# Two-layer network with four gated sequence mixers and a squared-ReLU MLP

A Trainium2 kernel in Tile, and a series of changes to it. Each change is traced through the code, then its result is given.

The kernel runs `L = 2` layers over 256 positions and 1024 channels: four mixers, gates that combine them, and an MLP that squares its ReLU. Engine calls are not issued at once. `Plan.note` records each one with its rank, its tiles and the earlier operations it must follow because their regions overlap, and `emit` later picks ready operations by rank and then by index. Projection weights arrive by DMA in half blocks, are split into a high and a low F32R part by ScalarE and VectorE, and are multiplied as three products that accumulate in one-bank PSUM tiles. Buffers of each tag in `TAGS` and `PSUM_TAGS` are reused by successive `Tile` objects, and the layer beneath turns the emitted order into semaphore waits.

## The inputs

The reference program's inputs, by name, type and shape:

~~~text
x: float32 [1, 256, 1024]
positions: int32 [1, 256]
attn_norm_g: float32 [2, 1024]
w_in: float32 [2, 1024, 8932]
rwkv_mu: float32 [2, 1696]
rwkv_w0: float32 [2, 512]
rwkv_w2: float32 [2, 32, 512]
rwkv_a0: float32 [2, 512]
rwkv_a2: float32 [2, 32, 512]
rwkv_g2: float32 [2, 96, 512]
rwkv_k_k: float32 [2, 512]
rwkv_k_a: float32 [2, 512]
rwkv_r_k: float32 [2, 512]
rwkv_ln_g: float32 [2, 512]
rwkv_ln_b: float32 [2, 512]
pool_w: float32 [2, 4, 128, 128]
pool_scale: float32 [2, 512]
ret_gn_g: float32 [2, 512]
gate_b: float32 [2, 4, 1024]
w_branch: float32 [2, 4, 512, 1024]
w_out: float32 [2, 1024, 1024]
mlp_norm_g: float32 [2, 1024]
mlp_up: float32 [2, 1024, 4096]
mlp_down: float32 [2, 4096, 1024]
final_norm_g: float32 [1024]
~~~

## The kernel

This version passes the check below. Parts that the changes do not touch are left out, as marked.

~~~python
import heapq
from collections import namedtuple
from contextlib import ExitStack, contextmanager
import numpy as np
import concourse.bass as bass
import concourse.tile as tile
from concourse import mybir
from concourse._compat import with_exitstack
F32 = mybir.dt.float32
F32R = mybir.dt.float32r
I32 = mybir.dt.int32
AF = mybir.ActivationFunctionType
ALU = mybir.AluOpType
AX = mybir.AxisListType.X
ADD, SUB, MUL, MAX, MIN = ALU.add, ALU.subtract, ALU.mult, ALU.max, ALU.min
P = 128
L = 2
D = 1024
S = 256
KD = D // P
NT = S // P
W = 512
CH = 64
NCH = S // CH
NP = 4
NB = NP
BS = 16
TOP, CHAIN, SPLIT, EVAC, NORM, SIDE_A, SIDE_D, SIDE_C, SQUARE, GEMM = 5, 4.2, 4, 4, 3.5, 3.2, 4.1, 2.4, 2, 1
RAW = 4
WARM = 2
TOPK = 64
EXPM05 = float(np.exp(-0.5))
BIG = 1.0e30
A_Q, A_K, A_V, A_QI, A_KI, A_WI = 0, 512, 640, 768, 1024, 1088
B_R, B_WD, B_K, B_V, B_AD, B_GD = 1092, 1604, 1636, 2148, 2660, 2692
C_0 = 2788
D_Q, D_K, D_V, D_G = 3300, 3556, 3812, 4324
G_0 = 4836
VG1, VG2, VMUR, VMUK, VMUV, VW0, VA0, VKK, VKA, VRK, VLG, VLB, VPS, VGN, VMY, VMX, VGB, VGF = (
    0, 8, 16, 20, 24, 28, 32, 36, 40, 44, 48, 52, 56, 60, 64, 65, 66, 98)
NV = 106
def block_names():
    n = ["yx"]
    for p in range(0, NP, 2):
        n += [f"rk{p}", f"vv{p}", f"rk{p + 1}"]
    n += ["drq", "drk", "rv0", "rv1", "rg0", "rg1", "akv", "aq0", "aq1", "aqi", "c0", "c1"]
    for i in (3, 2, 0, 1):
        for ch in range(2):
            n += [f"g{i}{2 * ch}", f"g{i}{2 * ch + 1}", f"b{i}{ch}"]
    n += [f"o{c}" for c in range(4)]
    for q in range(8):
        n += [f"u{2 * q}", f"u{2 * q + 1}", f"d{q}0", f"d{q}1"]
    return n
NAMES = block_names()
BLK = 2048
OFFS = {_n: _i * P * BLK for _i, _n in enumerate(NAMES)}
LAYER_W = len(NAMES) * P * BLK
def const_table():
    cols, at, off = [], {}, 0
    def put(name, a):
        nonlocal off
        a = np.ascontiguousarray(a, dtype=np.float64).reshape(P, -1)
        at[name] = (off, a.shape[1])
        off += a.shape[1]
        cols.append(a)
    p = np.arange(P)
    put("ident", np.eye(P))
    put("one", np.ones((P, 1)))
    put("sel", (p[:, None] // 64 == np.arange(2)[None, :]))
    f_att = np.power(np.float32(500000.0), -np.arange(0, 16, 2, dtype=np.float32) / np.float32(16))
    r = p % 64
    put("fA", np.where(r < 8, -1.0, 1.0) * np.where(r < 16, f_att[r % 8], 0.0))
    f_ret = np.float32(1.0) / np.power(np.float32(10000.0), np.linspace(0.0, 1.0, 16, dtype=np.float32))
    r = p % 32
    put("fD", np.where(r < 16, -1.0, 1.0) * f_ret[r % 16])
    put("ysc", np.where(p < 96, 0.5, 1.0))
    put("g_al", np.where(p < 96, 0.5, 0.0))
    t = np.arange(64)
    row = (p % 64)[:, None]
    put("gmask", np.concatenate([row < t[None, :], row <= t[None, :]], 1))
    put("scan", np.broadcast_to((np.arange(S) % CH != 0)[None, :], (P, S)))
    put("m2", (p[:, None] % 32) // 16 == np.arange(2)[None, :])
    put("d2", (p[:, None] % 64) // 32 == np.arange(2)[None, :])
    put("off", t[None, :] // 16 > row // 16)
    put("offT", t[None, :] // 16 < row // 16)
    put("bones", p[:, None] // 64 == p[None, :] // 64)
    put("caus", np.where(np.arange(S)[None, :] <= 128 + p[:, None], 0.0, -BIG))
    lg = np.log(1.0 - 2.0 ** (-5.0 - np.arange(8)))
    put("tri", p[:, None] <= p[None, :])
    hd = np.arange(2)[None, :] * 4 + p[:, None] // 32
    put("qdec", np.exp((p + 1.0)[None, None, :] * lg[hd][:, :, None]))
    put("kdec", np.exp((-p - 1.0)[None, None, :] * lg[hd][:, :, None]) * 32.0 ** -0.5)
    put("cdec", np.exp(128.0 * lg[hd]))
    win = 2.0 ** (1 + np.arange(4))
    ic = 1.0 / np.minimum(np.arange(1, 17)[None, :], win[:, None])
    put("ic", np.broadcast_to(ic[None], (P, 4, 16)))
    return np.concatenate(cols, 1).astype(np.float32), at
CONST, CAT = const_table()
NCONST = CONST.shape[1]
EARLY = CAT["gmask"][0]
TAGS = {
    "w": (2 * BLK // 4, 3), "wr": (2 * BLK // 4, 4), "vec": (NV, 2), "dv": (72, 2), "lw": (2 * W, 1), "pw": (4 * P, 1),
    "h0": (2 * NP * S, 1), "h1": (2 * NP * S, 1), "o": (2 * NP * S, 1), "oB": (2 * NP * S, 1), "n8": (KD * S, 1), "qk": (8 * S, 1),
    "x8": (KD * S, 1),
    "s1": (S, 6), "d4": (4 * 272, 4), "a4": (4 * S, 2), "gt": (2 * S, 2), "n2": (2 * S, 2), "a1": (S, 2),
    "rb": (S, 1), "ms": (NT, 2), "sh": (S + 1, 2), "xsh": (S, 1), "y": (S, 1),
    "B2": (2 * S, 2), "Bv": (S, NP), "ar": (NB * NCH * 128, 1), "gg": (2 * NB * NCH * 128, 1),
    "pc": (NB * NCH, 1), "zz": (NB * NCH * 128, 1),
    "rn": (NT * 2, 2), "pp": (NCH * 65, 2), "bk": (NCH * 128, 1), "tt": (NB * NCH * 64, 1),
    "xs": (NB * 64, 1), "st_b": (16, 2), "st_d": (16, 2), "av": (NT * P, 1), "wi": (NT * 4, 1),
    "m8": (8, 2), "mx": (8, 4),
}
PSUM_TAGS = {"psg": 3, "psb": 2, "psd": 1, "psa": 2}
PRODUCTS = ((0, 0), (0, 1), (1, 0))
SWITCH = 0.12
TICK = 10.24 / 3
class View:
    def __init__(self, tile, ap, path=()):
        self.tile, self.ap, self.path = tile, ap, path
    @property
    def shape(self):
        return self.ap.shape
    def then(self, name, *args, **kw):
        return View(self.tile, getattr(self.ap, name)(*args, **kw), self.path + ((name, args, kw),))
    def __getitem__(self, key):
        return self.then("__getitem__", key)
    def rearrange(self, *args, **kw):
        return self.then("rearrange", *args, **kw)
    def bitcast(self, dtype):
        return self.then("bitcast", dtype)
    def unsqueeze(self, axis):
        return self.then("unsqueeze", axis)
    def to_broadcast(self, shape):
        return self.then("to_broadcast", shape)
    def real(self):
        ap = self.tile.buf
        for name, args, kw in self.path:
            ap = getattr(ap, name)(*args, **kw)
        return ap
class Tile:
    def __init__(self, pool):
        self.pool, self.n, self.buf, self.left, self.ends, self.seen = pool, None, None, 0, {}, []
    def part(self, shape, dtype=F32):
        v = View(self, self.pool.bufs[0])
        v = v[:, 0:int(np.prod(shape[1:]))]
        if dtype != F32:
            v = v.bitcast(dtype)
        if len(shape) == 2:
            return v
        ax = "abcdefg"[:len(shape) - 1]
        return v.rearrange(f"p ({' '.join(ax)}) -> p {' '.join(ax)}", **dict(zip(ax, shape[1:])))
class Buffers:
    def __init__(self, bufs):
        self.bufs, self.free, self.next, self.count, self.waits = bufs, [(b, {}) for b in bufs], 0, 0, []
    def new(self):
        return Tile(self)
Op = namedtuple("Op", "eng op call args kw time rank deps tiles size columns half shares hold")
class Plan:
    LAG = {
# ... lines 160 to 165 left out
    def __init__(self, nc):
        self.ops, self.masks, self.level, self.hold = [], {}, [GEMM], 0.0
        for name, real in (("pe", nc.tensor), ("act", nc.scalar), ("dve", nc.vector), ("pool", nc.gpsimd), ("sp", nc.sync)):
            setattr(self, name, Plan.Engine(self, name, real))
    class Engine:
        def __init__(self, plan, name, real):
            self.plan, self.name, self.real = plan, name, real
        def __getattr__(self, op):
            call = getattr(self.real, op)
            return lambda *args, **kw: self.plan.note(self.name, op, call, args, kw)
    @contextmanager
    def rank(self, level):
        self.level.append(max(level, self.level[-1]))
        yield
        self.level.pop()
    @contextmanager
    def after(self, us):
        self.hold = us
        yield
        self.hold = 0.0
    @staticmethod
    def columns(op, args):
        if op == "transpose":
            return 128
        n, k = args[2].ap.free_size(), args[1].ap.shape[0]
        return n * k / 128 * (1 if args[2].ap.dtype == F32R else 2.5)
    def region(self, ap):
        key = (ap.space, ap.offset, ap.ap)
        if key not in self.masks:
            onchip = ap.space == bass.MemoryType.SB
            p0 = ap.start_partition() if onchip else 0
            idx = np.array([ap.offset - (p0 * ap.ap[0][0] if onchip else 0)])
            for st, cnt in ap.ap[1:] if onchip else ap.ap:
                idx = (idx[:, None] + st * np.arange(cnt if st else 1)[None, :]).reshape(-1)
            bits = np.zeros(idx.max() + 1, np.uint8)
            bits[idx] = 1
            self.masks[key] = (p0, p0 + ap.shape[0] if onchip else 1, int.from_bytes(np.packbits(bits, bitorder="little").tobytes(), "little"))
        return self.masks[key]
    def time(self, eng, op, args, kw, n):
        if eng == "pe":
            if op == "transpose":
                return 0.1095
            st, mv = args[1].ap, args[2].ap
            n, m = mv.free_size(), st.free_size()
            if mv.dtype == F32R:
                return 0.0015 + n / 2290
            return max(0.027, (0.0045 + max(n, m if m > 64 else 0) / 600) / (4 if m <= 32 else 2 if m <= 64 else 1))
        src = [a.ap.free_size() for a in list(args)[1:] + [kw.get("in_")] if isinstance(a, View)]
        n = max([n] + src)
        if eng == "act":
            return 0.188 + n * 0.000645 + (0.13 if "accum_out" in kw else 0)
        if eng == "dve":
            if op == "tensor_scalar":
                return 0.07 + n * 0.00062
            return 0.07 + n * 0.00104 + (0.05 if op == "scalar_tensor_tensor" and n < 512 else 0)
        if eng == "pool":
            if ALU.pow in args:
                return 0.165 * n + 0.3
            base, each = {"memset": (0.04, 0.00085), "tensor_copy": (0.12, 0.0034), "tensor_scalar": (0.16, 0.00115)}.get(op, (0.14, 0.0021))
            return base + n * each
        return 0.45
    def note(self, eng, op, call, args, kw):
# ... lines 228 to 231 left out
        for v in views:
# ... lines 233 to 235 left out
            for e in v.tile.seen:
                i, w, q0, q1, k = e
                hit = q0 < p1 and p0 < q1 and (k & m)
                if i != me and hit and (w or writes or v.ap.space == bass.MemoryType.PSUM):
                    deps.add(i)
                if not (writes and i != me and p0 <= q0 and q1 <= p1 and not (k & ~m)):
                    kept.append(e)
            kept.append((me, writes, p0, p1, m))
            v.tile.seen = kept
        tiles = list({id(v.tile): v.tile for v in views}.values())
        for t in tiles:
            if t.n is None:
                t.n = t.pool.count
                t.pool.count += 1
            t.left += 1
        o = out.ap if isinstance(out, View) else out
        if eng == "sp":
            size = o.nbytes()
        else:
            size = o.free_size()
        shares = eng == "pool" and op != "memset" or eng == "dve" and sum(
            isinstance(a, View) and a.ap.space == bass.MemoryType.SB and a.ap.free_size() > 1 for a in args[1:]) > 1
        self.ops.append(Op(eng, op, call, args, kw, self.time(eng, op, args, kw, size), self.level[-1], deps, tiles, size,
                           self.columns(op, args) if eng == "pe" else 0,
                           eng == "pe" and op == "matmul" and args[2].ap.dtype == F32R, shares, self.hold))
    def emit(self):
        n = len(self.ops)
        left = [len(o.deps) for o in self.ops]
        users = [[] for _ in range(n)]
        for i, o in enumerate(self.ops):
# ... lines 266 to 295 left out
        while count < n:
            best = None
            for e in free:
                t = free[e]
                if not ready[e]:
                    if not waiting[e]:
                        continue
                    t = max(t, waiting[e][0][0])
                if best is None or t < best[0]:
                    best = (t, e)
            assert best, "no instruction can get its buffers"
            t, e = best
            while waiting[e] and waiting[e][0][0] <= t + 1e-9:
                i = heapq.heappop(waiting[e])[1]
                heapq.heappush(ready[e], (-self.ops[i].rank, i))
# ... lines 311 to 359 left out
def kernel_body(ctx: ExitStack, tc: tile.TileContext, x_in, pos_in, w_in, vec_in, lora_in,
# ... lines 361 to 364 left out
    sb = ctx.enter_context(tc.tile_pool(name="sb", bufs=1))
    dr = ctx.enter_context(tc.tile_pool(name="dr", bufs=1, space=bass.MemoryType.DRAM))
    ps_ = ctx.enter_context(tc.tile_pool(name="ps", bufs=1, space=bass.MemoryType.PSUM))
    def single(shape, name):
        n = int(np.prod(shape[1:]))
        return Buffers([sb.tile([P, n], F32, name=name)[:, :]]).new().part(shape)
    def scratch(shape, name):
        b = Buffers([dr.tile(shape, F32, name=name)[:, :]])
        return View(b.new(), b.bufs[0])
    bufs = {t: Buffers([sb.tile([P, n], F32, name=f"{t}_{i}")[:, :] for i in range(k)]) for t, (n, k) in TAGS.items()}
    for t, k in PSUM_TAGS.items():
        bufs[t] = Buffers([ps_.tile([P, 512], F32, name=f"{t}{i}")[:, :] for i in range(k)])
    def gps():
        return wtile([P, 512], "psg")
    def bps():
        return wtile([P, 512], "psb")
    def dps():
        return wtile([P, 512], "psd")
    def aps():
        return wtile([P, 512], "psa")
    def wtile(shape, tag, dtype=F32):
        return bufs[tag].new().part(shape, dtype)
    def s1():
        return wtile([P, S], "s1")
    def d4():
        return wtile([P, 4, 272], "d4")
    def a4():
        return wtile([P, 4, S], "a4")
    ct = single([P, NCONST], "ct")
    x = wtile([P, KD, S], "x8")
    v0 = wtile([P, NV], "vec")
    def load(l, name, b):
        o = l * LAYER_W + OFFS[name] + b * P * (BLK // 2)
        t = wtile([P, 2, BLK // 4], "w")
        with plan.rank(SPLIT):
            sp.dma_start(out=t, in_=w_in[o:o + P * (BLK // 2)].rearrange("(p h n) -> p h n", p=P, h=2))
        return t
    with plan.rank(TOP):
# ... lines 403 to 407 left out
        sp.dma_start(out=ct[:, 0:EARLY], in_=const_in[:, 0:EARLY])
    def cc(name):
        o, n = CAT[name]
        return ct[:, o:o + n]
# ... lines 412 to 446 left out
    def rope_tables():
# ... lines 448 to 458 left out
        for j, col in enumerate(("fA", "fD")):
            dve.tensor_scalar(ang[:, j, :], posf, cc(col), None, MUL)
        dve.tensor_scalar(n, ang, float(1.0 / two_pi), magic, MUL, ADD)
        dve.tensor_scalar(n, n, magic, None, SUB)
# ... lines 463 to 467 left out
        dve.tensor_tensor(rc, rc, n, ADD)
        dve.tensor_scalar(rc, rc, lim, -lim, MIN, MAX)
        act.activation(out=tab, in_=tab, func=AF.Sin)
        cs["A"], cs["D"] = tab[:, :, 0, :], tab[:, :, 1, :]
    def parts(l, name):
        for b in range(2):
            t = first if (l, name, b) == (0, NAMES[0], 0) else load(l, name, b)
            for q in range(2):
                hl = wtile([P, 2, BLK // 4], "wr", F32R)
                with plan.rank(SPLIT):
                    act.activation(out=hl[:, 0, :], in_=t[:, q, :], func=AF.Copy)
                    dve.tensor_tensor(hl[:, 1, :], t[:, q, :], hl[:, 0, :].bitcast(F32), SUB)
                yield b, q, (hl[:, 0, :], hl[:, 1, :])
    def gemm_t(l, name, xs):
        ps = gps().rearrange("p (j s) -> p j s", j=2)
        for j, q, hl in parts(l, name):
            wt = [h.rearrange("p (k c) -> p k c", k=4) for h in hl]
            for i, (a, b) in enumerate(PRODUCTS):
                for k in range(4):
                    kk = 4 * q + k
                    pe.matmul(ps[:, j, :], wt[a][:, k, :], xs[b][:, kk, :],
                              start=(kk == 0 and i == 0), stop=(kk == KD - 1 and i == 2))
        return ps
    def gemm_n(l, names, xs, pss=None, first=True, last=True):
        pss = pss or [gps() for _ in range(NT)]
        for m, name in enumerate(names):
            for b2, q, hl in parts(l, name):
                kk = 4 * m + 2 * b2 + q
                for i, (a, b) in enumerate(PRODUCTS):
                    for t in range(NT):
                        pe.matmul(pss[t], xs[b][:, kk, t * P:(t + 1) * P], hl[a],
                                  start=(first and kk == 0 and i == 0),
                                  stop=(last and kk == 4 * len(names) - 1 and i == 2))
        return pss
    def gemm_c(l, name, xs):
        for b, q, hl in parts(l, name):
            wt = [h.rearrange("p (k c) -> p k c", k=4) for h in hl]
            def into(ps, first=True, last=True):
                for i, (a, b_) in enumerate(PRODUCTS):
                    for k in range(4):
                        pe.matmul(ps, wt[a][:, k, :], xs[b_][:, k, :], start=(first and k == 0 and i == 0),
                                  stop=(last and k == 3 and i == 2))
            yield 2 * b + q, into
    def scaled(k, hi, lo, ps, sc):
        act.activation(out=hi, in_=ps, func=AF.Copy, scale=sc)
        dve.scalar_tensor_tensor(lo, ps, sc, hi.bitcast(F32), MUL, SUB)
    def copied2(hi, lo, src):
        act.activation(out=hi, in_=src, func=AF.Copy)
        dve.tensor_tensor(lo, src, hi.bitcast(F32), SUB)
    def sum_channels(ss, n, nn, sq):
        for t in range(NT):
            pe.matmul(ss[:, t:t + 1], sq[:, t * P:(t + 1) * P], cc("one"),
                      start=(n == 0 and t == 0), stop=(n == nn - 1 and t == 1))
    class Squares:
        def __init__(self, adder, soon=False):
            self.ss, self.adder, self.soon = dps()[:, 0:NT], adder, soon
        def tile(self, k):
            return wtile([P, 2, S], "gt") if k else a4()[:, 0:2, :]
        def add(self, k, sq):
            n, eng = sq.shape[1], self.adder
            if k == 0:
                self.sums = sq
            elif k < 6 or not self.soon:
                eng.tensor_tensor(self.sums[:, 0:n, :], self.sums[:, 0:n, :], sq, ADD)
            if k + n == (6 if self.soon else KD):
                eng.tensor_tensor(self.sums[:, 0, :], self.sums[:, 0, :], self.sums[:, 1, :], ADD)
                sum_channels(self.ss, 0, 3 if self.soon else 1, self.sums[:, 0, :])
            if k >= 6 and self.soon:
                for j in range(n):
                    sum_channels(self.ss, k - 5 + j, 3, sq[:, j, :])
    def inv_rms(ss):
        ms = wtile([P, NT], "ms")
        dve.tensor_scalar(ms, ss, 1.0 / D, 1e-5, MUL, ADD)
        pool.tensor_tensor(ms, ms, nhalf[:, 0:NT], ALU.pow)
        ps = dps()
        for t in range(NT):
            pe.transpose(ps[:, t * P:(t + 1) * P], ms[:, t:t + 1].to_broadcast([P, P]), ident)
        rb = wtile([P, S], "rb")
        act.activation(out=rb, in_=ps[:, 0:S], func=AF.Copy)
        return rb
    class Halves:
        def __init__(self, tiles, a):
            self.tiles, self.a = tiles, a
        def __getitem__(self, i):
            p, k, s = i
            if isinstance(k, slice):
                return self.tiles[k.start // 4][p, self.a, k.start % 4:k.start % 4 + k.stop - k.start, s]
            return self.tiles[k // 4][p, self.a, k % 4, s]
    def new_hT(tags=("h0", "h1")):
        t = [wtile([P, 2, NP, S], tag, F32R) for tag in tags]
        return Halves(t, 0), Halves(t, 1)
    def new_oT(tag="o"):
        t = wtile([P, 2, NP, S], tag, F32R)
        return t[:, 0], t[:, 1]
# ... lines 562 to 580 left out
    HALF = (slice(0, 64), slice(64, 128))
    x_d = scratch([P, KD * S], "x_d").rearrange("p (k s) -> p k s", k=KD)
    def shift(ps, mu, mu1, out_):
        a = wtile([P, S + 1], "sh")
        pool.memset(a[:, 0:1], 0.0)
        act.activation(out=a[:, 1:S + 1], in_=ps, func=AF.Copy, scale=mu)
        dve.scalar_tensor_tensor(out_, ps, mu1, a[:, 0:S], MUL, ADD)
# ... lines 588 to 590 left out
        def product(name):
            if names.index(name) >= RAW:
                return gemm_t(l, name, hT)
            ps = gemm_t(l, name, xr)
            out_ = wtile([P, 2, S], "n2")
            with plan.rank(CHAIN):
                dve.tensor_tensor(out_, ps, rb.unsqueeze(1).to_broadcast([P, 2, S]), MUL)
            return out_
# ... lines 599 to 623 left out
    def mixer_b(l, rkv, xsh, y_):
# ... lines 625 to 634 left out
        def derive(p):
# ... lines 636 to 653 left out
            dve.tensor_tensor_scan(csum, cc("scan"), tw, 0.0, MUL, ADD)
            pp = wtile([P, NCH, 65], "pp")
            pool.memset(pp[:, :, 0:1], 1.0)
            c3 = csum.rearrange("p (c t) -> p c t", c=NCH)
            act.activation(out=pp[:, :, 1:65], in_=c3, func=AF.Exp, scale=-0.5 * EXPM05)
            pinv = s1()
            act.activation(out=pinv, in_=csum, func=AF.Exp, scale=0.5 * EXPM05)
            pool.tensor_copy(pc[:, b, :], pp[:, :, 64])
            k2 = s1()
            act.activation(out=k2, in_=ta, func=AF.Identity, scale=dv[:, 24 + p:25 + p], bias=dv[:, 28 + p:29 + p])
            dve.tensor_tensor(k2, k2, k, MUL)
            rk = s1()
            dve.scalar_tensor_tensor(rk, r, v[:, VRK + p:VRK + p + 1], k2, MUL, MUL)
            dve.tensor_tensor(ar[:, b, :, 1, :], pp[:, :, 1:65], r.rearrange("p (c t) -> p c t", c=NCH), MUL)
            rne = wtile([P, NT, 2, 64], "s1")
            act.activation(out=rne, in_=rn.unsqueeze(3).to_broadcast([P, NT, 2, 64]), func=AF.Copy)
            kb = bps().rearrange("p (j s) -> p j s", j=2)
            for t in range(NT):
                pe.transpose(kb[:, 0, t * P:(t + 1) * P], rne[:, t].rearrange("p e c -> p (e c)"), ident)
            pe.matmul(kb[:, 1, :], cc("bones"), rk, start=True, stop=True)
            kk = s1()
            dve.scalar_tensor_tensor(kk, k, v[:, VKK + p:VKK + p + 1], kb[:, 0, :], MUL, MUL)
            ka = s1()
            dve.scalar_tensor_tensor(ka, ta, 1.0, kk, ADD, MUL)
            dve.tensor_tensor(ar[:, b, :, 0, :], pp[:, :, 0:64], kk.rearrange("p (c t) -> p c t", c=NCH), MUL)
            bk = wtile([P, NCH, 2, 64], "bk")
            pi3 = pinv.rearrange("p (c t) -> p c t", c=NCH)
            ka3 = ka.rearrange("p (c t) -> p c t", c=NCH)
            k23 = k2.rearrange("p (c t) -> p c t", c=NCH)
            for e in range(2):
                h = HALF[e]
                dve.scalar_tensor_tensor(bk[h, :, e, :], ka3[h], -0.5, pi3[h], MUL, MUL)
                dve.tensor_tensor(bk[h, :, 1 - e, :], k23[h], pi3[h], MUL)
            nps = bps().rearrange("p (c d) -> p c d", c=NCH)
            for c in range(NCH):
                pe.transpose(nps[:, c, :], bk[:, c, :, :].rearrange("p a t -> p (a t)"), ident)
            act.activation(out=nat[:, b, :, :], in_=nps, func=AF.Copy)
            v3 = vv.rearrange("p (c t) -> p c t", c=NCH)
            vps = bps().rearrange("p (c d) -> p c d", d=64)
            for c in range(NCH):
                for e in range(2):
                    pe.matmul(vps[HALF[1 - e], c, :], v3[HALF[e], c, :], ident[HALF[e], 64 * e:64 * e + 64],
                              start=True, stop=True, tile_position=(64 * e, 64 - 64 * e))
            for e in range(2):
                act.activation(out=zz[HALF[1 - e], b, :, e, :], in_=vps[HALF[1 - e], 0:NCH, :], func=AF.Copy)
            dve.tensor_tensor(vv, kb[:, 1, :], vv, MUL)
            gps_ = [bps().rearrange("p (c m) -> p c m", c=NCH) for _ in range(2)]
            for c in range(NCH):
                for e in range(2):
                    pe.matmul(gps_[e][:, c, :], bk[HALF[e], c, :, :].rearrange("p a t -> p (a t)"),
                              ar[HALF[e], b, c, :, :].rearrange("p a t -> p (a t)"), start=True, stop=True)
            for e in range(2):
                dve.tensor_tensor(gg[:, e, b].rearrange("p c a t -> p c (a t)"), gps_[e],
                                  cc("gmask").unsqueeze(1).to_broadcast([P, NCH, P]), MUL)
        def inverse():
            nonlocal tt
            quads = [slice(32 * g, 32 * g + 32) for g in range(4)]
            m2, d2, nu = cc("m2"), cc("d2"), NB * NCH
            xt = wtile([P, BS, 2, BS], "B2")
            for g in range(4):
                d = g % 2
                dve.transpose(out=xt[quads[g]], in_=gg[quads[g], g // 2, :, :, 0, 32 * d:32 * d + 32].rearrange(
                    "s p c (j t) -> s t j (p c)", j=2))
            inv = wtile([P, BS, BS], "s1")
            dve.tensor_scalar(inv, xt[:, :, 0, :], m2[:, 0:1], None, MUL)
            dve.scalar_tensor_tensor(inv, xt[:, :, 1, :], m2[:, 1:2], inv, MUL, ADD)
            pool.memset(inv.rearrange("u t s -> u (t s)")[:, 0:BS * BS:BS + 1], 1.0)
            for j in range(1, BS - 1):
                n = BS - 1 - j
                up = s1()[:, 0:n * j].rearrange("u (t s) -> u t s", s=j)
                dve.tensor_tensor(up, inv[:, j, 0:j].unsqueeze(1).to_broadcast([P, n, j]),
                                  inv[:, j + 1:BS, j].unsqueeze(2).to_broadcast([P, n, j]), MUL)
                dve.tensor_tensor(inv[:, j + 1:BS, 0:j], inv[:, j + 1:BS, 0:j], up, ADD)
            n8 = wtile([P, 2, nu, 64], "n8")
            dt, dn = n8[:, 0], n8[:, 1]
            f, e2t = dt, dn
            for dst, src in ((dt, inv.rearrange("u t s -> u s t")), (dn, inv)):
                y2 = wtile([P, BS, 2, BS], "B2")
                dve.tensor_scalar(y2[:, :, 0, :], src, m2[:, 0:1], None, MUL)
                act.activation(out=y2[:, :, 1, :], in_=src, func=AF.Copy, scale=m2[:, 1:2])
                half = wtile([P, nu, 2 * BS], "B2")
                dve.transpose(out=half.rearrange("p u (j t) -> p t j u", j=2), in_=y2)
                act.activation(out=dst[:, :, 0:32], in_=half, func=AF.Copy, scale=d2[:, 0:1])
                dve.tensor_scalar(dst[:, :, 32:64], half, d2[:, 1:2], None, MUL)
            et, en = (wtile([P, nu, 64], "a4") for _ in range(2))
            tt = wtile([P, NB, NCH, 64], "tt")
            t_ = tt.rearrange("p b c t -> p (b c) t")
            def products(left, right, evict):
                for i0 in range(0, nu, nu // 2):
                    ps = bps().rearrange("p (u t) -> p u t", t=64)
                    for i in range(nu // 2):
                        for e in range(2):
                            h = HALF[e]
                            pe.matmul(ps[h, i, :], left(e, i0 + i)[h], right(e, i0 + i)[h], start=True, stop=True)
                    evict(slice(i0, i0 + nu // 2), ps)
            def off(name):
                return cc(name).unsqueeze(1).to_broadcast([P, nu // 2, 64])
            def of(t):
                return lambda e, u: t[:, u, :]
            def sub(e, u):
                return gg[:, e, u // NCH, u % NCH, 0, :]
            products(sub, of(dt), lambda us, ps: dve.tensor_tensor(et[:, us, :], ps, off("offT"), MUL))
            products(of(dt), sub, lambda us, ps: dve.tensor_tensor(en[:, us, :], ps, off("off"), MUL))
            products(of(et), of(dn), lambda us, ps: dve.tensor_tensor(f[:, us, :], ps, dn[:, us, :], ADD))
            products(of(en), of(et), lambda us, ps: act.activation(out=e2t[:, us, :], in_=ps, func=AF.Copy))
            products(of(e2t), of(f), lambda us, ps: dve.tensor_tensor(t_[:, us, :], ps, f[:, us, :], ADD))
        def recur(y):
            for c in range(NCH):
                so, sn = s_bd[c % 3], s_bd[(c + 1) % 3]
                xp = bps().rearrange("p (g t) -> p g t", t=64)
                for p in range(NB):
                    for e in range(2):
                        h = HALF[e]
                        pe.matmul(xp[h, p, :], gg[:, e, p, c, 0, :], zz[:, p, c, e, :], start=True, stop=(c == 0))
                        if c:
                            pe.matmul(xp[h, p, :], ar[:, p, c, 0, :], so[:, p, e, :], start=False, stop=True)
                xs = wtile([P, NB, 64], "xs")
                act.activation(out=xs, in_=xp[:, 0:NB, :], func=AF.Copy)
                up = bps().rearrange("p (g t) -> p g t", t=64)
                for p in range(NB):
                    for e in range(2):
                        h = HALF[e]
                        pe.matmul(up[h, p, :], tt[h, p, c, :], xs[h, p, :], start=True, stop=True)
                act.activation(out=zz[HALF[0], :, c, 0, :], in_=up[HALF[0], 0:NB, :], func=AF.Copy)
                dve.tensor_copy(zz[HALF[1], :, c, 1, :], up[HALF[1], 0:NB, :])
                if c < NCH - 1:
                    sp_ = bps().rearrange("p (g t) -> p g t", t=64)
                    for p in range(NB):
                        for e in range(2):
                            h = HALF[e]
                            pe.matmul(sp_[h, p, :], nat[:, p, c, e * 64:(e + 1) * 64], zz[:, p, c, e, :],
                                      start=True, stop=True)
                    for e in range(2):
                        h = HALF[e]
                        pcb = pc[h, :, c:c + 1].to_broadcast([64, NB, 64])
                        if c:
                            dve.tensor_tensor(sn[h, :, e, :], sp_[h, 0:NB, :], so[h, :, e, :], ADD)
                            dve.tensor_tensor(sn[h, :, e, :], sn[h, :, e, :], pcb, MUL)
                        else:
                            dve.tensor_tensor(sn[h, :, e, :], sp_[h, 0:NB, :], pcb, MUL)
                if c % 2:
                    yp = bps()[:, 0:NB * P]
                    for p in range(NB):
                        for e in range(2):
                            for d in (c - 1, c):
                                h, so = HALF[d % 2], s_bd[d % 3]
                                o_ = p * P + e * 64
                                if d:
                                    pe.matmul(yp[h, o_:o_ + 64], ar[:, p, d, 1, :], so[:, p, e, :],
                                              start=True, stop=False)
                                pe.matmul(yp[h, o_:o_ + 64], gg[:, e, p, d, 1, :], zz[:, p, d, e, :],
                                          start=(d == 0), stop=True)
                    y(c // 2, yp)
        def finish(t, yp):
            ts_ = slice(t * P, (t + 1) * P)
            cn = group_norm(yp, 2 * NB, 64e-5, lambda: wtile([P, W], "B2"), "st_b")
            ps = bps().rearrange("p (g t) -> p g t", t=P)
            for b in range(NB):
                pe.transpose(ps[:, b, :], cn[:, b * P:(b + 1) * P], ident)
            gp = bps().rearrange("p (g t) -> p g t", t=P)
            for b in range(NB):
                pe.matmul(gp[:, b, :], lw[0:96, 0, b * P:(b + 1) * P], y_[0:96, ts_], start=True, stop=True)
            on = wtile([P, NB, P], "B2")
            for b in range(NB):
# ... lines 818 to 828 left out
    SHUF_A = [(i ^ 8) if i < 16 else i for i in range(32)]
    SHUF_D = [i ^ 16 for i in range(32)]
    def rotate(dst, src, n, tab, mask, new):
        sh = new()[:, 0:n, 0:S]
        dve.stream_shuffle(sh, src, mask)
        dve.tensor_tensor(sh, sh, tab[:, 1, :].unsqueeze(1).to_broadcast([P, n, S]), MUL)
        dve.tensor_tensor(dst, src, tab[:, 0, :].unsqueeze(1).to_broadcast([P, n, S]), MUL)
        dve.tensor_tensor(dst, dst, sh, ADD)
# ... lines 837 to 903 left out
    def proj_c(l, hT):
        c0 = d4()
        pool.memset(c0[:, :, 0:16], 0.0)
        for j in range(2):
            ps = gemm_t(l, f"c{j}", hT)
            with plan.rank(EVAC):
                act.activation(out=c0[:, 2 * j:2 * j + 2, 16:272], in_=ps, func=AF.Copy)
        return c0
# ... lines 912 to 934 left out
    def proj_a(l, hT):
        qk = wtile([P, 8, S], "qk")
        vT = wtile([P, S], "a1")
        ps = gemm_t(l, "akv", hT)
        with plan.rank(EVAC):
            act.activation(out=qk[:, 0, :], in_=ps[:, 0, :], func=AF.Copy)
            dve.tensor_copy(vT, ps[:, 1, :])
        for j, nm in enumerate(("aq0", "aq1", "aqi")):
            ps = gemm_t(l, nm, hT)
            with plan.rank(EVAC):
                act.activation(out=qk[:, 2 * j + 2:2 * j + 4, :], in_=ps, func=AF.Copy)
        return qk, vT
# ... lines 947 to 1015 left out
    def raw(v, xr, k, eng=act):
        hi, sc = xr[0][:, k, :], v[:, VG1 + k:VG1 + k + 1]
        if eng is act:
            act.activation(out=hi, in_=x[:, k, :], func=AF.Copy, scale=sc)
        else:
            pool.tensor_scalar(hi, x[:, k, :], sc, 0.0, MUL, ADD)
        dve.scalar_tensor_tensor(xr[1][:, k, :], x[:, k, :], sc, hi.bitcast(F32), MUL, SUB)
    ss = Squares(dve)
    xr = new_hT(("o", "oB"))
    for c in range(4):
# ... lines 1026 to 1028 left out
        sq = ss.tile(2 * c)
# ... lines 1030 to 1032 left out
    for l in range(L):
# ... lines 1034 to 1062 left out
        def gate(i, c, tag="gt"):
            ps = gemm_t(l, f"g{i}{c}", hT)
            gt = wtile([P, 2, S], tag)
            for j in range(2):
                o_ = 40 + 8 * i + 2 * c + j
                with plan.rank(EVAC):
                    act.activation(out=gt[:, j, :], in_=ps[:, j, :], func=AF.Tanh, scale=0.5, bias=dv[:, o_:o_ + 1])
            return gt
# ... lines 1071 to 1100 left out
        for c in range(4):
# ... lines 1102 to 1106 left out
            sq = ss.tile(2 * c)
# ... lines 1108 to 1114 left out
        def up(n):
            q, j = n // 2, n % 2
            if j == 0:
                hids[q] = new_oT(("h0", "h1")[q % 2])
            hid = hids[q]
            ps = gemm_t(l, f"u{n}", xT)
            r = wtile([P, 2, S], "n2")
            dve.scalar_tensor_tensor(r, ps, 0.0, rb.unsqueeze(1).to_broadcast([P, 2, S]), MAX, MUL)
            pool.tensor_tensor(r, r, r, MUL)
            copied2(hid[0][:, 2 * j:2 * j + 2, :], hid[1][:, 2 * j:2 * j + 2, :], r)
        up(0)
        for q in range(8):
            for n in (2 * q + 1, 2 * q + 2) if q < 6 else (13, 14, 15)[:21 - 3 * q]:
                up(n)
            for ch in range(2):
                for j, into in gemm_c(l, f"d{q}{ch}", hids[q]):
# ... lines 1131 to 1137 left out
                    with plan.rank(NORM):
                        dve.tensor_tensor(xc, acc[pair][:, 0:n, :], xc, ADD)
                        sq = ss.tile(k0)[:, 0:n, :]
# ... lines 1141 to 1160 left out
    def tb(m, cols):
        if m.shape[1] == 256:
            return m.reshape(KD, P, 2, P).transpose(2, 1, 0, 3)
        if cols:
            return m.reshape(4, P, 2, 2, P).transpose(2, 1, 3, 0, 4)
        return m.reshape(2, 2, P, W).transpose(0, 2, 1, 3)
# ... lines 1167 to 1209 left out
    def rows(o, a):
        vec[:, o:o + a.shape[1] // P] = a.reshape(L, -1, P)
# ... lines 1212 to 1234 left out
def kernel(**inputs):
# ... lines 1236 to 1239 left out
    for name, a in pack(inputs).items():
        a = np.ascontiguousarray(a)
        arrays[f"in_{name}_dram"] = a
        args.append(nc.dram_tensor(f"in_{name}_dram", a.shape, mybir.dt.from_np(a.dtype), kind="ExternalInput").ap())
    args.append(nc.dram_tensor("out_0_dram", (P, KD, S), F32, kind="ExternalOutput").ap())
# ... lines 1245 to 1249 left out
~~~

## The check

Each version is built for the chip and then run in the instruction-level simulator with its race detector on. The run must end, and the outputs must be finite and agree with the reference within bounds. A version can fail by a data race (a PSUM bank conflict among them), a semaphore race, a deadlock, NaN or inf, wrong values, a read of memory that it has not written, or a refusal by the build. The simulator fills memory that was never written with NaN and refuses most reads of bytes that still belong to an earlier tile. Tile gives a tile its slot at its first write; tiles of one tag take their slots in the order in which the code first writes them, while other ready work may be reordered; a deadlock over slots is found when the kernel is built.

## Change 1, to the kernel above

This one passes the check and is taken as given; some later changes start from it.

~~~diff
--- before.py
+++ after.py
@@ -25,7 +25,7 @@
 NP = 4
 NB = NP
 BS = 16
-TOP, CHAIN, SPLIT, EVAC, NORM, SIDE_A, SIDE_D, SIDE_C, SQUARE, GEMM = 5, 4.2, 4, 4, 3.5, 3.2, 4.1, 2.4, 2, 1
+TOP, CHAIN, SPLIT, EVAC, NORM, SIDE_A, SIDE_D, SIDE_C, SQUARE, GEMM = 5, 4.2, 4, 4, 3.5, 4.05, 4.1, 3.9, 2, 1
 RAW = 4
 WARM = 2
 TOPK = 64
~~~

## Change 2, to the kernel above

~~~diff
--- before.py
+++ after.py
@@ -486,7 +486,7 @@
                 for k in range(4):
                     kk = 4 * q + k
                     pe.matmul(ps[:, j, :], wt[a][:, k, :], xs[b][:, kk, :],
-                              start=(kk == 0 and i == 0), stop=(kk == KD - 1 and i == 2))
+                              start=(j == 0 and kk == 0 and i == 0), stop=(j == 1 and kk == KD - 1 and i == 2))
         return ps
     def gemm_n(l, names, xs, pss=None, first=True, last=True):
         pss = pss or [gps() for _ in range(NT)]
~~~

The change makes gemm_t set start only on the first matmul of its j == 0 half and stop only on the last matmul of its j == 1 half. Two things are to be checked: whether the start matmul runs before every j == 1 matmul into the same bank of ps, and whether ps[:, 0, :] is complete and readable for its consumers without a stop of its own.

`gps()` gives `[P, 512]` fp32, 2 KiB per partition, which is one whole bank. Half `j == 0` owns columns 0-255 and `j == 1` columns 256-511, with 24 matmuls each. `parts` runs `for b in range(2):` outermost and `gemm_t` takes that index as `j`, so the start matmul has the lowest index of the 48, and the `act.activation(out=hl[:, 0, :], in_=t[:, q, :], func=AF.Copy)` feeding it precedes the copy feeding `j == 1`. Ranks match within the call, the heap key `(-self.ops[i].rank, i)` takes the lower index, and both first matmuls need the same `xs[0][:, 0, :]`. The copies are the first writes of `wr` tiles, which keep the code's order, and `note` gives every view of a PSUM tile the same region, so it chains all 48 matmuls. The start goes first. The Trainium skill's PSUM page says it clears the bits of the whole bank and that PSUM writes land in issue order, so the first `j == 1` matmul overwrites and the other 23 add.

A consumer such as `act.activation(out=qk[:, 0, :], in_=ps[:, 0, :], func=AF.Copy)` reads the same PSUM tile, so `deps.add(i)` orders it after the last of the 48 matmuls, the one with `stop`, and through the chain after the `j == 0` writes. The same page gives `last_mm` no effect on hardware and says that hardware allows a synchronised read inside a group; here the read comes after the whole group. `ps[:, 0, :]` is complete when read.

Verdict: it passes the check.

Result: the version passed the check.

## Change 3, on top of change 1

~~~diff
--- before.py
+++ after.py
@@ -80,7 +80,6 @@
     put("gmask", np.concatenate([row < t[None, :], row <= t[None, :]], 1))
     put("scan", np.broadcast_to((np.arange(S) % CH != 0)[None, :], (P, S)))
     put("m2", (p[:, None] % 32) // 16 == np.arange(2)[None, :])
-    put("d2", (p[:, None] % 64) // 32 == np.arange(2)[None, :])
     put("off", t[None, :] // 16 > row // 16)
     put("offT", t[None, :] // 16 < row // 16)
     put("bones", p[:, None] // 64 == p[None, :] // 64)
@@ -708,7 +707,7 @@
         def inverse():
             nonlocal tt
             quads = [slice(32 * g, 32 * g + 32) for g in range(4)]
-            m2, d2, nu = cc("m2"), cc("d2"), NB * NCH
+            m2, nu = cc("m2"), NB * NCH
             xt = wtile([P, BS, 2, BS], "B2")
             for g in range(4):
                 d = g % 2
@@ -724,39 +723,63 @@
                 dve.tensor_tensor(up, inv[:, j, 0:j].unsqueeze(1).to_broadcast([P, n, j]),
                                   inv[:, j + 1:BS, j].unsqueeze(2).to_broadcast([P, n, j]), MUL)
                 dve.tensor_tensor(inv[:, j + 1:BS, 0:j], inv[:, j + 1:BS, 0:j], up, ADD)
+            e2t, et = (wtile([P, nu, 64], "a4") for _ in range(2))
+            dt, dn = (e2t.rearrange("p u t -> p (u t)").rearrange("p (x u t) -> p x u t", x=2, t=32)[:, i]
+                      for i in range(2))
             n8 = wtile([P, 2, nu, 64], "n8")
-            dt, dn = n8[:, 0], n8[:, 1]
-            f, e2t = dt, dn
+            en, f = n8[:, 0], n8[:, 1]
             for dst, src in ((dt, inv.rearrange("u t s -> u s t")), (dn, inv)):
                 y2 = wtile([P, BS, 2, BS], "B2")
                 dve.tensor_scalar(y2[:, :, 0, :], src, m2[:, 0:1], None, MUL)
                 act.activation(out=y2[:, :, 1, :], in_=src, func=AF.Copy, scale=m2[:, 1:2])
-                half = wtile([P, nu, 2 * BS], "B2")
-                dve.transpose(out=half.rearrange("p u (j t) -> p t j u", j=2), in_=y2)
-                act.activation(out=dst[:, :, 0:32], in_=half, func=AF.Copy, scale=d2[:, 0:1])
-                dve.tensor_scalar(dst[:, :, 32:64], half, d2[:, 1:2], None, MUL)
-            et, en = (wtile([P, nu, 64], "a4") for _ in range(2))
+                dve.transpose(out=dst.rearrange("p u (j t) -> p t j u", j=2), in_=y2)
             tt = wtile([P, NB, NCH, 64], "tt")
             t_ = tt.rearrange("p b c t -> p (b c) t")
-            def products(left, right, evict):
-                for i0 in range(0, nu, nu // 2):
-                    ps = bps().rearrange("p (u t) -> p u t", t=64)
-                    for i in range(nu // 2):
-                        for e in range(2):
-                            h = HALF[e]
-                            pe.matmul(ps[h, i, :], left(e, i0 + i)[h], right(e, i0 + i)[h], start=True, stop=True)
-                    evict(slice(i0, i0 + nu // 2), ps)
+            def each(half, f_):
+                ps = bps().rearrange("p (u t) -> p u t", t=64)
+                us = slice(half * nu // 2, (half + 1) * nu // 2)
+                for u in range(us.start, us.stop):
+                    f_(ps, u, u - us.start, u // NCH, u % NCH)
+                return ps, us
             def off(name):
                 return cc(name).unsqueeze(1).to_broadcast([P, nu // 2, 64])
-            def of(t):
-                return lambda e, u: t[:, u, :]
-            def sub(e, u):
-                return gg[:, e, u // NCH, u % NCH, 0, :]
-            products(sub, of(dt), lambda us, ps: dve.tensor_tensor(et[:, us, :], ps, off("offT"), MUL))
-            products(of(dt), sub, lambda us, ps: dve.tensor_tensor(en[:, us, :], ps, off("off"), MUL))
-            products(of(et), of(dn), lambda us, ps: dve.tensor_tensor(f[:, us, :], ps, dn[:, us, :], ADD))
-            products(of(en), of(et), lambda us, ps: act.activation(out=e2t[:, us, :], in_=ps, func=AF.Copy))
-            products(of(e2t), of(f), lambda us, ps: dve.tensor_tensor(t_[:, us, :], ps, f[:, us, :], ADD))
+            for half in range(2):
+                def e_t(ps, u, i, b, c):
+                    for g in range(4):
+                        e, d = g // 2, g % 2
+                        pe.matmul(ps[HALF[e], i, 32 * d:32 * d + 32], gg[quads[g], e, b, c, 0, :], dt[quads[g], u, :],
+                                  start=True, stop=True, tile_position=(32 * g, 64 * e))
+                ps, us = each(half, e_t)
+                dve.tensor_tensor(et[:, us, :], ps, off("offT"), MUL)
+                def e_n(ps, u, i, b, c):
+                    for g in range(4):
+                        pe.matmul(ps[quads[g], i, :], dt[quads[g], u, :], gg[quads[g], g // 2, b, c, 0, :],
+                                  start=True, stop=True, tile_position=(32 * g, 32 * g))
+                ps, us = each(half, e_n)
+                dve.tensor_tensor(en[:, us, :], ps, off("off"), MUL)
+            for half in range(2):
+                def f_n(ps, u, i, b, c):
+                    for g in range(4):
+                        e, d = g // 2, g % 2
+                        if i == 0:
+                            pe.matmul(ps[HALF[e], :, 32 * d:32 * d + 32], ident[quads[g], 64 * e:64 * e + 64],
+                                      dn[quads[g], u:u + nu // 2, :], start=True, stop=False, tile_position=(32 * g, 64 * e))
+                        pe.matmul(ps[HALF[e], i, 32 * d:32 * d + 32], et[quads[g], u, :], dn[quads[g], u, :],
+                                  start=False, stop=True, tile_position=(32 * g, 64 * e))
+                ps, us = each(half, f_n)
+                act.activation(out=f[:, us, :], in_=ps, func=AF.Copy)
+            for half in range(2):
+                def e2_t(ps, u, i, b, c):
+                    for e in range(2):
+                        pe.matmul(ps[HALF[e], i, :], en[HALF[e], u, :], et[HALF[e], u, :], start=True, stop=True)
+                ps, us = each(half, e2_t)
+                act.activation(out=e2t[:, us, :], in_=ps, func=AF.Copy)
+            for half in range(2):
+                def last(ps, u, i, b, c):
+                    for e in range(2):
+                        pe.matmul(ps[HALF[e], i, :], e2t[HALF[e], u, :], f[HALF[e], u, :], start=True, stop=True)
+                ps, us = each(half, last)
+                dve.tensor_tensor(t_[:, us, :], ps, f[:, us, :], ADD)
         def recur(y):
             for c in range(NCH):
                 so, sn = s_bd[c % 3], s_bd[(c + 1) % 3]
~~~

The change rewrites inverse to keep dt and dn compact inside e2t's tile, use quadrant-tiled matmuls, and add dn in PSUM through an ident matmul in f_n. Two things are to be checked: whether every write to e2t comes after the last read of dt and dn, and whether each region f_n seeds from dn still has its has_written bits set when its et product accumulates.

`nu` is 16, so `e2t` has 1024 columns; `dt` is the first 512 and `dn` the rest, all views of one `Tile`. `note` compares their regions, and the write `act.activation(out=e2t[:, us, :], in_=ps, func=AF.Copy)` is noted after the last reads, in `e_n` and `f_n`. That place holds. In `f_n`, the `g == 1` seed has `start=True` on the bank and partitions 0-63 that `g == 0` has seeded, which clears those bits; seven of the eight `g == 0` products then overwrite `dn`. This fault is real, but `f_n` reads `et`, which comes from `e_t`, so `e_t` runs earlier.

In `e_t`, `g == 0` and `g == 1` both have `e = 0`. They write `ps[HALF[0], i, 0:32]` and `ps[HALF[0], i, 32:64]`: one bank, partitions 0-63, at `tile_position` (0, 0) and (32, 0). The Trainium skill's TensorE page says different row tiles run concurrently, about 4 ns apart, and its PSUM page leaves it to software to keep them from writing one bank and quadrant at the same time. The two matmuls are adjacent on one engine with no wait between them, so program order is all that separates them, and their 32-column writes collide.

Verdict: it fails with a data race.

Result: the version failed with a data race.

~~~text
PsumBankConflict: PSUM bank conflict (core 0): PE WRITE(psb0_140) and the earlier PE WRITE(psb0_140) both use PSUM bank 3, partitions 0-31, and nothing orders them: the earlier instruction is PE instruction #773 and engine PE is only synchronized with PE instructions through #760. PSUM collision: two Tensor Engine matmuls from different row tiles (stationary operands at SBUF partitions 0 and 32, tiling mode 32x64) write the same PSUM bank quadrant (partitions 0-63 and 0-63) without ordering. The PE array runs different row tiles of one tiling mode concurrently; on trn2 this is NRT error 1004 (PSUM_COLLISION) at 4 or more fp32 columns per matmul and silently wrong sums at 1-2 columns. Order the two with a semaphore wait, or put them on different banks. (neuron-cc's scheduler fences such pairs, in a pass concourse does not run; Tile serializes the accesses to each PSUM bank.)
[cut]
~~~

## Change 4, on top of change 1

~~~diff
--- before.py
+++ after.py
@@ -480,13 +480,13 @@
                 yield b, q, (hl[:, 0, :], hl[:, 1, :])
     def gemm_t(l, name, xs):
         ps = gps().rearrange("p (j s) -> p j s", j=2)
-        for j, q, hl in parts(l, name):
+        for q, j, hl in parts(l, name):
             wt = [h.rearrange("p (k c) -> p k c", k=4) for h in hl]
             for i, (a, b) in enumerate(PRODUCTS):
                 for k in range(4):
                     kk = 4 * q + k
                     pe.matmul(ps[:, j, :], wt[a][:, k, :], xs[b][:, kk, :],
-                              start=(kk == 0 and i == 0), stop=(kk == KD - 1 and i == 2))
+                              start=(j == 0 and kk == 0 and i == 0), stop=(j == 1 and kk == KD - 1 and i == 2))
         return ps
     def gemm_n(l, names, xs, pss=None, first=True, last=True):
         pss = pss or [gps() for _ in range(NT)]
~~~

The change makes gemm_t unpack the pairs from parts as q, j instead of j, q, and sets start and stop once for the whole of ps. Two things are to be checked: whether the start matmul precedes every other matmul into that bank of ps, and whether each piece parts yields holds, as tb packs it, the output columns j and channels q that gemm_t assigns to it.

`parts` yields its pieces as (0,0), (0,1), (1,0), (1,1). The first piece still becomes `q = 0, j = 0`, and its first matmul carries the only `start`; it has the lowest index of the call's 48 matmuls at one rank, and its weight copy is noted before all others. It clears the one bank that `ps` fills, and the first `j == 1` matmul overwrites clear bits. That place holds.

For a 256-column block, `tb` returns `m.reshape(KD, P, 2, P).transpose(2, 1, 0, 3)`, whose axes are column half, partition, channel tile, column. `load` skips `b * P * (BLK // 2)` elements, 131072 for `b = 1`, exactly one column half, and its `h=2` split puts channel tiles 0-3 in `t[:, 0, :]` and 4-7 in `t[:, 1, :]`. The first index is therefore the column half and the second the channel group.

Piece (0,1) holds columns 0-127 of tiles 4-7, but is multiplied by `xs` tiles 0-3 into `ps[:, 1, :]`. Piece (1,0) holds columns 128-255 of tiles 0-3, but meets `xs` tiles 4-7 and is added to `ps[:, 0, :]`. In each half 12 of 24 matmuls are wrong, so every `gemm_t` projection returns finite but wrong numbers.

Verdict: it gives wrong values.

Result: the version gave wrong values.

~~~text
output 0 (1, 256, 1024): relative error 1.224e+00 (under 2e-2 is asked for); farthest at (0, 126, 107): 3.770657539367676 for -1.801173210144043
~~~
